# A change to a kernel

A Trainium2 kernel in Tile. Each change is traced through the code before it is run; then its result is given, and at the end why.

## The inputs

From the reference program:

~~~python
D_MODEL = 2048
BATCH = 1
SEQ = 256
DEPTH = 1
MIX_WIDTH = D_MODEL
ATTN_WIDTH = MIX_WIDTH // 2
CONV_WIDTH = MIX_WIDTH - ATTN_WIDTH
HEAD_DIM = 128
N_HEADS = ATTN_WIDTH // HEAD_DIM
CONV_GROUP = 128
N_CONV_GROUPS = CONV_WIDTH // CONV_GROUP
CONV_K = 3
IN_WIDTH = 3 * ATTN_WIDTH + 3 * CONV_WIDTH
MOBA_BLOCK = 256
MOBA_TOPK = 3
Q_CHUNK = 32
D_FF = 5632
FFN_CONV_K = 3
EPS = 1e-6
NEG_INF = -1e30
kernel_name = "hybrid_moba_shortconv_convffn_block"
_drawn_inputs = setup_inputs
def setup_inputs(seed: int = 0) -> dict:
    key = jax.random.key(seed)
    ks = jax.random.split(key, 20)
    f32 = jnp.float32
    nrm = lambda k, shape, s: jax.random.normal(k, shape, f32) * s
    gain = lambda k, shape: 1.0 + 0.02 * jax.random.normal(k, shape, f32)
    return {
        "x": jax.random.normal(ks[0], (BATCH, SEQ, D_MODEL), f32),
        "c": jax.random.normal(ks[1], (BATCH, D_MODEL), f32),
        "w_ada": nrm(ks[2], (DEPTH, D_MODEL, 6 * D_MODEL), 0.5 * D_MODEL ** -0.5),
        "b_ada": nrm(ks[3], (DEPTH, 6 * D_MODEL), 0.02),
        "norm1_g": gain(ks[4], (DEPTH, D_MODEL)),
        "w_in": nrm(ks[5], (DEPTH, D_MODEL, IN_WIDTH), D_MODEL ** -0.5),
        "q_norm_g": gain(ks[6], (DEPTH, HEAD_DIM)),
        "k_norm_g": gain(ks[7], (DEPTH, HEAD_DIM)),
        "conv_w": nrm(ks[8], (DEPTH, CONV_K, CONV_WIDTH), CONV_K ** -0.5),
        "conv_b": nrm(ks[9], (DEPTH, CONV_WIDTH), 0.02),
        "attn_out_g": gain(ks[10], (DEPTH, ATTN_WIDTH)),
        "conv_out_g": gain(ks[11], (DEPTH, CONV_WIDTH)),
        "w_out": nrm(ks[12], (DEPTH, MIX_WIDTH, D_MODEL), MIX_WIDTH ** -0.5),
        "norm2_g": gain(ks[13], (DEPTH, D_MODEL)),
        "w_ffn_up": nrm(ks[14], (DEPTH, D_MODEL, 2 * D_FF), D_MODEL ** -0.5),
        "ffn_conv_w": nrm(ks[15], (DEPTH, FFN_CONV_K, 2 * D_FF), FFN_CONV_K ** -0.5),
        "ffn_conv_b": nrm(ks[16], (DEPTH, 2 * D_FF), 0.02),
        "w_ffn_down": nrm(ks[17], (DEPTH, D_FF, D_MODEL), D_FF ** -0.5),
    }
def setup_inputs(seed=0):
    import zlib
    import numpy as np
    out = dict(_drawn_inputs(seed))
    spreads = {}
    factors = {'norm1_g': 7.366,
     'q_norm_g': 8.0,
     'k_norm_g': 8.0,
     'conv_b': 8.0,
     'attn_out_g': 8.0,
     'conv_out_g': 8.0,
     'norm2_g': 8.0,
     'ffn_conv_b': 8.0}
    for name, (base, spread) in spreads.items():
        noise = np.random.default_rng([zlib.crc32(name.encode()), seed]).standard_normal(out[name].shape)
        drawn = base * np.exp(spread * noise) if base else spread * noise
        out[name] = __import__('jax').numpy.asarray(drawn.astype(out[name].dtype))
    for name, factor in factors.items():
        out[name] = (out[name] * factor).astype(out[name].dtype)
    return out
~~~

## The kernel

This version passes the check below. Parts that the changes do not touch are left out, as marked.

~~~python
from contextlib import ExitStack
import concourse.bass as bass
import concourse.tile as tile
from concourse import mybir
from concourse.masks import make_identity
from concourse._compat import with_exitstack
F32 = mybir.dt.float32
F32R = mybir.dt.float32r
AF = mybir.ActivationFunctionType
ALU = mybir.AluOpType
AX = mybir.AxisListType
P = 128
D = 2048
S = 256
NK = D // P
ATT = 1024
HD = 128
NH = 8
DFF = 5632
EPS = 1e-6
SCALE = HD ** -0.5
NEG = -1e30
SH1, SC1, G1, SH2, SC2, G2 = range(6)
CFG = {'plan': [['a', 0, 6], ['b', 0, 6],
          ['x', [6, 7, 8, 9, 10, 11, 12, 13, 14, 15, 16, 17, 18, 19, 20, 21],
           [[0, 1, 2, 3], [4, 5, 6, 7], [8, 9, 10, 11]], [[0, 'A'], [1, 'A'], [0, 'B'], [1, 'B']],
           [[1, 2, 3], [1, 2, 3], [1, 2, 3], [1, 2, 3], [1, 2, 3], [1, 2, 3], [1, 2, 3], [1, 2, 3], [1, 2, 3],
            [1, 2, 3], [1, 2, 3], [1, 2, 3], [1, 2, 3], [1, 2, 3], [1, 2, 3], [1, 2, 3]]]],
 'last': 12,
 'gate_rows': [24, 28, 32, 36, 40, 44, 48, 52, 56, 60, 64, 68, 72, 76, 80, 84],
 'unit_act': [0, 1, 2, 3, 4, 5, 6, 7],
 'join': [[-8, -6], [4, 6]],
 'ada': [[0, 2, 256, False, 0, 5], [2, 0, 2048, False, 26, 22], [5, 0, 2048, False, 40, 32],
         [0, 8, 512, True, 11, 12], [3, 8, 512, False, 55, 7], [4, 0, 1024, False, 23, 22], [0, 4, 512, True, 4, 6],
         [0, 12, 512, False, 17, 4], [1, 4, 512, False, 3, 7], [4, 12, 512, False, 67, 8], [1, 8, 1024, False, 9, 8],
         [1, 2, 256, True, 1, 2], [4, 8, 512, False, 64, 8], [3, 0, 1024, False, 46, 10]],
 'bufs': [42, 6, 6, 3, 3],
 'turns': [['c', 0, 2], ['v', 0, 2], ['g', 0, 2], ['x', 0, 2], ['q', 0, 2], ['q', 2, 4], ['c', 2, 4], ['k', 0, 4],
           ['g', 2, 4], ['x', 2, 4], ['x', 4, 8], ['v', 2, 4], ['g1', 4, 8], ['k1', 4, 8], ['v0', 4, 8], ['c', 4, 8],
           ['g0', 4, 8], ['v1', 4, 8], ['q1', 4, 8], ['q0', 4, 16], ['k0', 4, 8], ['k0', 8, 16], ['v0', 8, 16],
           ['q1', 8, 12], ['q1', 12, 16], ['k1', 8, 16], ['v1', 8, 16], ['c0', 8, 16], ['x0', 8, 16], ['g0', 8, 16],
           ['x1', 8, 16], ['c1', 8, 16], ['g1', 8, 16]],
 'fill': [[3, 12]],
 'fill_at': [0, 14, 11],
 'tr3': 0,
 'keep': {},
 'taps': [1, 0, 22],
 'sslag': 1,
 'split': 8,
 'heads': [2, 8, 8, 4, 5, 5, 4, 4],
 'head_steps': [1, 1, 2, 3, 5],
 'conv': [[1, 3, 3, 3, 5, 8, 8, 8], [1, 2, 3, 2, 2, 3, 5, 5]],
 'qk': [[3, 5], [3, 7]],
 'norms': [52, 55],
 'x1': 47,
 'fcols': 14,
 'vload': 17,
 'slag': [[1, 3], [8, 12]],
 'hold': [1, 1, 0],
 'evac': [1, 1, 1],
 'sq': [5, 8, 2],
 'tr': [4, 7, 3],
 'part': 2,
 'up': [0, 1, 3],
 'gate': [7, 8, 14, 15],
 'cls': {'add': 2,
         'h2_rest': 1,
         'att_n': 1,
         'qk_norm': 0,
         'out_norm': 0,
         'cols': -1,
         'conv_q': 0,
         'att_q': -1,
         'up_gate': 2,
         'hold_a': 2,
         'spread': 1,
         'conv_m': 0,
         'ffn_cols': 0,
         'h_chunks': 1,
         'evac_a': 2,
         'evac_down': 0,
         'conv_p': 1,
         'up_conv': 2,
         'att_p': 0,
         'ss_part': 0,
         'up_sum': -1,
         'sq_out': -1,
         'att_s': -1,
         'tr_out': 1,
         'evac': 1,
         'qk_stat': 2,
         'load_x': 1,
         'att_t': 0,
         'att_o': 2,
         'gate_down': -1,
         'conv_g': 2,
         'conv_c': -1,
         'evac_in': 0,
         'qk_root': 0,
         'evac_out': -1,
         'bias': -1,
         'add_bias': -1,
         'up_silu': 2,
         'ss_cols': -1,
         'sum_rows': 1,
         'evac_sum': -1,
         'join_load': 1,
         'join_sum': 2},
 'up0': [[1, 2, 4], [0, 3, 4], [0, 2, 2], [0, 1, 3], [2, 2, 4], [2, 4, 6]],
 'la': 2,
 'near': 3,
 'h2_wide': 12,
 'direct': 4,
 'spill': [8, 3],
 'back': [2, 3, 8, 9],
 'x_first': [1, 2, 3, 4, 6, 8, 9, 10, 11, 12, 13, 14, 18, 20, 21, 22, 26, 27, 30, 31, 34, 37, 42, 43, 44, 45, 47, 48,
             49, 50, 51, 53, 56, 60, 61, 62, 65, 66, 67, 69, 74, 80, 82],
 'h_act': True,
 'h_lag': 0,
 'hi_late': [1, 2, 3, 9, 11, 12, 17, 18, 19, 20, 22, 23, 28, 30, 31, 39, 42, 44, 45, 47, 49, 51, 53, 54, 56, 57, 59,
             61, 65, 66, 70, 71, 72, 76, 77, 78, 79, 80, 82, 83],
 'first_hi': True,
 'cut': [4, 4, 4, 4, 4],
 'fold': 3,
 'twos': [],
 'part_lead': [4, 3, 2],
 'far': None,
 'sums_lead': 2,
 'sums_after': True}
@with_exitstack
def tile_block(
    ctx: ExitStack,
    tc: tile.TileContext,
    x, c, w_ada, b_ada, norm1_g, w_in, q_norm_g, k_norm_g, conv_w, conv_b,
    attn_out_g, conv_out_g, w_out, norm2_g, w_up, fcw, fcb, w_down, out,
):
    nc = tc.nc
    mm = nc.tensor.matmul
    act = nc.scalar.activation
    V = nc.vector
    const = ctx.enter_context(tc.tile_pool(name="const", bufs=1))
    sb = ctx.enter_context(tc.tile_pool(name="sb", bufs=1))
    ps = ctx.enter_context(tc.tile_pool(name="ps", bufs=1, space=bass.MemoryType.PSUM))
    ctx.enter_context(tc.manual_schedule())
    def bank(name):
        return ps.tile([P, 512], F32, tag="b", bufs=8, name=name)
    N_T2K, N_T1K, N_RAW, N_HL, N_T4K = CFG["bufs"]
    def t2k(name, dt=F32):
        return sb.tile([P, 512], dt, tag="t2k", bufs=N_T2K, name=name)
    def t1k(name, dt=F32):
        return sb.tile([P, 256], dt, tag="t1k", bufs=N_T1K, name=name)
    def small(n, name):
        return sb.tile([P, n], F32, tag="small", bufs=16, name=name, padded_shape=[P, 32])
    def t4k(name, dt=F32):
        return sb.tile([P, 1024], dt, tag="t4k", bufs=N_T4K, name=name)
    def rows(t, srcs, queue):
        at = 0
        for src, r in srcs:
            queue.dma_start(t[at:at + r, :], src)
            at += r
    def by_p(v):
        return v.rearrange("(r p) -> r p", p=P)
    vcb = t1k("vcb")
    vc, vb, nb = vcb[:, :P], vcb[:, P:], 112
    rows(vc, [(by_p(c[0]), 16)], nc.scalar)
    rows(vb[16:], [(by_p(b_ada[0]), 96)], nc.scalar)
    ident = const.tile([P, P], F32, name="ident")
    make_identity(nc, ident)
    ones = const.tile([P, P], F32, name="ones")
    nc.vector.memset(ones, 1.0)
    onesr = const.tile([P, P], F32R, name="onesr")
    V.tensor_copy(onesr, ones)
    mask = const.tile([P, P], F32, name="mask")
    nc.gpsimd.memset(mask, 0.0)
    nc.gpsimd.affine_select(out=mask, in_=mask, compare_op=ALU.is_ge, fill=NEG, base=0,
                            pattern=[[-1, P]], channel_multiplier=1)
    maskb, identb = (const.tile([P, P], mybir.dt.bfloat16, name=n) for n in ("maskb", "identb"))
    V.tensor_copy(maskb, mask)
    V.tensor_copy(identb, ident)
    rows(vb, [(by_p(norm1_g[0]), 16)], nc.gpsimd)
    def to_cols(v, n, name):
        p = bank("pv_" + name)
        nc.tensor.transpose(p[:, :n], v[:n, :], ident[:n, :n])
        t = const.tile([P, n], F32, name=name)
        act(t, p[:, :n], AF.Copy)
        return t
    def rsqrt_a(ss, n, scale):
        m, t = small(n, "rsm"), small(n, "rst")
        V.tensor_scalar(m, ss, scale, EPS, op0=ALU.mult, op1=ALU.add)
        act(t, m, AF.Sqrt)
        return m, t
    def rsqrt_b(r, m, t):
        V.reciprocal(out=r, in_=t)
        V.scalar_tensor_tensor(out=t, in0=r, scalar=-0.5, in1=r, op0=ALU.mult, op1=ALU.mult)
        V.tensor_tensor(out=t, in0=t, in1=m, op=ALU.mult)
        V.scalar_tensor_tensor(out=r, in0=t, scalar=1.5, in1=r, op0=ALU.add, op1=ALU.mult)
    def rsqrt(r, ss, n, scale):
        rsqrt_b(r, *rsqrt_a(ss, n, scale))
    pending, ready = [], []
    def want(issue, key=None):
        pending.append((issue, key))
    def load_next():
        if not pending:
            return
        issue, key = pending.pop(0)
        if isinstance(issue, Ada):
            issue.home()
            return
        t = sb.tile([P, 4, 512], F32, tag="raw", bufs=N_RAW, name="raw")
        issue(t)
        ready.append((key, t))
    def take(key):
        n = [k for k, _ in ready].index(key)
        return ready.pop(n)[1]
    def w_load(w, k0, nk, cols):
        def issue(t):
            if len(cols) == 1:
                a, n = cols[0]
                nc.sync.dma_start(
                    t[:, :nk, :n], w[0, k0 * P:(k0 + nk) * P, a:a + n].rearrange("(k p) f -> p k f", p=P))
            else:
                at = 0
                for a, n in cols:
                    nc.sync.dma_start(
                        t[:, :nk, at:at + n],
                        w[0, k0 * P:(k0 + nk) * P, a:a + n].rearrange("(k p) f -> p k f", p=P))
                    at += n
        return issue
    splits, halfway = [], []
    held = []
    def weight_sums(n):
        t = take(("w", n))
        V.tensor_tensor(out=t[:, 1::2], in0=t[:, 1:3], in1=t[:, 3:4].to_broadcast([P, 2, 512]), op=ALU.add)
        V.tensor_tensor(out=t[:, 2], in0=t[:, 1], in1=t[:, 2], op=ALU.add)
        V.tensor_tensor(out=t[:, 0], in0=t[:, 0], in1=t[:, 2], op=ALU.add)
        held.append(t)
    def split_hi(i, gate=None):
        half = slots[i][1]
        t = held.pop(0) if half == "B" else take(("w", i))
        n = {"A": 3, "B": 4}.get(half, half)
        if gate is not None:
            w = t[:, :n]
            V.tensor_tensor(out=w, in0=w, in1=gB[gate].unsqueeze(1).to_broadcast([P, n, 512]), op=ALU.mult)
        hi = sb.tile([P, 4, 512], F32R, tag="hi", bufs=N_HL, name="hi")
        act(hi[:, :n], t[:, :n], AF.Copy)
        halfway.append((t, hi, n))
    def split_lo():
        t, hi, n = halfway.pop(0)
        lo = sb.tile([P, 4, 512], F32R, tag="lo", bufs=N_HL, name="lo")
        V.tensor_tensor(out=lo[:, :n], in0=t[:, :n], in1=hi[:, :n].bitcast(F32), op=ALU.subtract)
        splits.append((hi, lo))
        load_next()
    csil = const.tile([P, NK], F32, name="csil")
    crep = const.tile([P, NK, 32], F32, name="crep")
    A1 = const.tile([P, NK], F32, name="A1")
    B1 = const.tile([P, NK], F32, name="B1")
    A2 = const.tile([P, NK], F32, name="A2")
    B2 = const.tile([P, NK], F32, name="B2")
    class Ada:
        def __init__(self, part, c0, n, pe):
            self.part, self.c0, self.n, self.pe = part, c0, n, pe
            self.rows = 2048 // n
            self.tiles = NK // self.rows
            self.nch = n // P
            self.acc = None
            self.two = []
        def want(self, r):
            a = self.part * D + self.c0 * P
            k0 = r * self.rows
            def issue(t):
                nc.sync.dma_start(self.view(t), w_ada[0, k0 * P:(k0 + self.rows) * P, a:a + self.n]
                                  .rearrange("(k p) f -> p k f", p=P))
            return issue
        def home(self):
            what = f"ada{self.part}_{self.c0}"
            self.acc = sb.tile([P, 4, 512], F32, tag="raw", bufs=N_RAW, name=what).rearrange("p a b -> p (a b)")
            nc.gpsimd.memset(self.acc, 0.0)
            a = self.part * D + self.c0 * P
            nc.gpsimd.dma_start(self.acc[0:1, :], b_ada[0:1, a:a + self.n])
        def view(self, t):
            return t.rearrange("p a b -> p (a b)").rearrange("p (k f) -> p k f", f=self.n)
        def consume(self, r):
            t = self.view(take((self, r)))
            if r == 0 and self.acc is None:
                what = f"ada{self.part}_{self.c0}"
                self.acc = (bank(what) if self.pe else t4k(what) if self.n > 512 else t2k(what))[:, :self.n]
            for j in range(self.rows):
                i = self.rows * r + j
                if self.pe:
                    q = 32 * (j % 4)
                    mm(self.acc[q:q + 32, :], crep[:, i, :], t[:, j, :],
                       start=(r == 0 and j < 4), stop=(r == self.tiles - 1 and j >= self.rows - 4),
                       tile_position=(0, q))
                elif i == 0 and self.n <= 1024:
                    V.tensor_scalar(self.acc, t[:, j, :], csil[:, i:i + 1], None, op0=ALU.mult)
                else:
                    V.scalar_tensor_tensor(out=self.acc, in0=t[:, j, :], scalar=csil[:, i:i + 1],
                                           in1=self.acc, op0=ALU.mult, op1=ALU.add)
            load_next()
        def gate(self):
            return self.part in (G1, G2)
        def evac(self):
            if self.pe:
                ev = t2k(f"adae{self.part}_{self.c0}")[:, :self.n]
                act(ev, self.acc, AF.Copy)
                self.acc = ev
        def sum_rows(self):
            p = bank(f"adab{self.part}")
            for j in range(4):
                q = slice(32 * j, 32 * j + 32)
                mm(p[q, :], ones[:, :32], self.acc[:, 512 * j:512 * j + 512], start=True, stop=True,
                   tile_position=(0, 32 * j))
            r = t2k(f"adar{self.part}")
            act(r, p, AF.Copy)
            for j in range(4):
                nc.gpsimd.dma_start(gsum[self.part == G2:(self.part == G2) + 1, 512 * j:512 * j + 512],
                                    r[32 * j:32 * j + 1, :])
        def spread(self):
            i = int(self.part == G2)
            nc.gpsimd.dma_start(self.acc, gsum[i:i + 1, :].to_broadcast([P, D]))
            for f in range(4):
                gB[self.part, f] = self.acc[:, 512 * f:512 * f + 512]
# ... lines 323 to 349 left out
    gsum = nc.dram_tensor("gate_sums", (2, D), F32, kind="Internal").ap()
    gB = {}
    slots, tasks, extra = [], {}, {}
    def at(i, f, *a):
        tasks.setdefault(i, []).append((CFG["cls"].get(f.__name__, 0), f, a))
# ... lines 355 to 359 left out
    QK = ["q0", "k0", "v0", "q1", "k1", "v1"]
    CV = ["c0", "x0", "g0", "c1", "x1", "g1"]
    COL = {"q0": 0, "q1": 1, "k0": 2, "k1": 3, "v0": 4, "v1": 5, "g0": 6, "g1": 7, "c0": 8, "c1": 9,
           "x0": 10, "x1": 11}
    def halves(v):
        return v[:, :256], v[:, 256:]
# ... lines 366 to 381 left out
    def evac_in(f):
        if in_last.get(f) == now[0]:
            done.add(f)
        for t in range(2):
            p = mainp[f][t]
            if (f, t) not in pacc:
                pacc[f, t] = t2k(f"pa_{f}{t}")
                act(pacc[f, t], p, AF.Copy)
            else:
                V.tensor_tensor(out=pacc[f, t], in0=p, in1=pacc[f, t], op=ALU.add)
    in_last = {}
    slots_begun = []
    def pair_load(k, f):
        def issue(t):
            n = 1 if not slots_begun else 2
            slots_begun.append(f)
            for j in range(0, 2, n):
                nc.sync.dma_start(t.rearrange("p (k h) f -> p k (h f)", k=2)[:, j:j + n],
                                  w_in[0, (k + j) * P:(k + j + n) * P, COL[f] * 512:COL[f] * 512 + 1024]
                                  .rearrange("(k p) f -> p k f", p=P))
        return issue
# ... lines 403 to 415 left out
        def near(f, d):
            u = uses[f]
            n = u.index(i) + d
            return 0 <= n < len(u) and abs(u[n] - i) <= CFG["keep"].get(f, CFG["near"])
        def go(hi, lo, fs=fs, k=k, new=[not near(f, -1) for f in fs], end=[not near(f, 1) for f in fs]):
            m = 4 // len(fs)
            for h, f in enumerate(fs):
                mm_tok(f, hi[:, h::len(fs)], lo[:, h::len(fs)], [hT[k + j] for j in range(m)], m, new[h], end[h])
        def go_first(hi, lo, fs=fs, end=[not near(f, 1) for f in fs]):
            for f in fs:
                mainp[f] = [bank(f"m{f}{t}") for t in range(2)]
            for low in (False, True):
                for k in range(2):
                    for h, f in enumerate(fs):
                        for v in hT[k][:1 if low else 2]:
                            for t in range(2):
                                mm(mainp[f][t], v[:, t * P:(t + 1) * P], (lo if low else hi)[:, 2 * k + h],
                                   start=k == 0 and not low and v is hT[k][0], stop=low and k == 1 and end[0])
# ... lines 434 to 440 left out
    N_IN = len(slots)
    mixT = {}
    x1, x1T = {}, {}
    ss2 = const.tile([P, 4, 2], F32, name="ss2")
    rAC = {}
    def load_x():
        for t in range(2):
            for f in range(4):
                x1[t, f] = t2k(f"x1_{t}{f}")
                nc.sync.dma_start(x1[t, f], x[0, t * P:(t + 1) * P, f * 512:(f + 1) * 512])
    def evac_a(f):
        done.add("ea")
        for t in range(2):
            y = t2k(f"y{f}{t}")
            V.scalar_tensor_tensor(out=y, in0=mainp["A", f][t], scalar=rAC["A"][:, t:t + 1], in1=gB[G1, f],
                                   op0=ALU.mult, op1=ALU.mult)
            V.tensor_tensor(out=x1[t, f], in0=y, in1=x1[t, f], op=ALU.add)
    ya = {}
    def hold_a(f):
        assert ("A", f) in done
        for t in range(2):
            ya[t, f] = t2k(f"y{f}{t}")
            act(ya[t, f], mainp["A", f][t], AF.Copy, scale=rAC["A"][:, t:t + 1])
    def evac_out(f):
        assert ("C", f) in done
        done.add(f"ev{f}")
        for t in range(2):
            y = ya[t, f]
            V.scalar_tensor_tensor(out=y, in0=mainp["C", f][t], scalar=rAC["C"][:, t:t + 1], in1=y,
                                   op0=ALU.mult, op1=ALU.add)
            V.tensor_tensor(out=y, in0=y, in1=gB[G1, f], op=ALU.mult)
            V.tensor_tensor(out=x1[t, f], in0=y, in1=x1[t, f], op=ALU.add)
    def sq_out(f):
        assert f"ev{f}" in done
        done.add(f"sq{f}")
        for t in range(2):
            act(t2k("x1s"), x1[t, f], AF.Square, accum_out=ss2[:, f, t:t + 1])
    def rows_of(t, f):
        return out[0, t * P:(t + 1) * P, f * 512:(f + 1) * 512]
    def spill(f):
        assert f"sq{f}" in done and f"tr{f}" in done
        for t in range(2):
            nc.scalar.dma_start(rows_of(t, f), x1.pop((t, f)))
    def unspill(f):
        for t in range(2):
            x1[t, f] = t2k(f"x1_{t}{f}")
            nc.sync.dma_start(x1[t, f], rows_of(t, f))
    def tr_out(f):
        assert f"ev{f}" in done
        done.add(f"tr{f}")
        for h in range(2):
            p = bank(f"x1t{f}{h}")
            for k in range(2):
                for t in range(2):
                    nc.tensor.transpose(p[:, k * 256 + t * P:k * 256 + (t + 1) * P],
                                        x1[t, f][:, (2 * h + k) * P:(2 * h + k + 1) * P], ident)
            x1T[f * 2 + h] = t2k(f"x1T{f}{h}")
            act(x1T[f * 2 + h], p, AF.Copy)
    def ss_part():
        assert {"sq0", "sq1", "sq2"} <= done
        done.add("part")
        V.tensor_reduce(out=ss2[:, 3], in_=ss2[:, :3].rearrange("p f t -> p t f"), axis=AX.X, op=ALU.add)
        V.tensor_scalar(ss2[:, 3], ss2[:, 3], 1.0 / D, EPS, op0=ALU.mult, op1=ALU.add)
        act(small(2, "pre"), ss2[:, 3], AF.Sqrt)
    seq = [(g, part, k) for part, k0 in (("A", 0), ("C", 8)) for k in (k0, k0 + 4) for g in (0, 1)]
    seq += [(g, part, k) for g in (2, 3) for part, k0 in (("A", 0), ("C", 8)) for k in (k0, k0 + 4)]
    for n, (f, part, k) in enumerate(seq):
        def go(hi, lo, part=part, f=f, k=k, tf=n == len(seq) - 1):
            mm_tok((part, f), hi, lo, [mixT[k + j] for j in range(4)], 4, k % 8 == 0, k % 8 == 4, tf, (part, f) == ("C", 3))
            if k % 8 == 4:
                done.add((part, f))
# ... lines 512 to 522 left out
    N_OUT = len(slots)
# ... lines 524 to 531 left out
        def one(t, s, i):
            V.scalar_tensor_tensor(out=y[t][:, s], in0=g[i][:, :s.stop - s.start], scalar=r[:, t:t + 1], in1=gB[G1, f][:, s],
                                   op0=ALU.mult, op1=ALU.mult)
            if i == 2:
                V.scalar_tensor_tensor(out=ss2[:, 3, 1:2], in0=q[:, 1:2], scalar=1.0 / D, in1=ss2[:, 3, 1:2],
                                       op0=ALU.mult, op1=ALU.add)
            V.tensor_tensor(out=x1[t, f][:, s], in0=y[t][:, s], in1=x1[t, f][:, s], op=ALU.add)
            act(t2k("x1s")[:, s], x1[t, f][:, s], AF.Square, accum_out=q[:, i:i + 1])
        def root(t, i):
            V.scalar_tensor_tensor(out=m[:, t:t + 1], in0=q[:, i:i + 1], scalar=1.0 / D, in1=ss2[:, 3, t:t + 1],
                                   op0=ALU.mult, op1=ALU.add)
            act(nrm["t"][:, t:t + 1], m[:, t:t + 1], AF.Sqrt)
# ... lines 544 to 551 left out
    def diag(t):
        r = nrm["r"][:, t:t + 1]
        rsqrt_b(r, nrm["m"][:, t:t + 1], nrm["t"][:, t:t + 1])
        nrm["d", t] = t1k("n2d")[:, :P]
        V.tensor_scalar(nrm["d", t], ident, r, None, op0=ALU.mult)
# ... lines 557 to 571 left out
    def h2_rest(ks):
        h2_chunks(ks, rB[0])
    def h2_chunks(ks, rB):
        assert all((part, c) in done for part in (SC2, SH2) for c in ks)
# ... lines 576 to 608 left out
    def pair(t):
        return t.rearrange("p (k t) -> p k t", k=2)
# ... lines 611 to 634 left out
    def up_sum(grp, one):
# ... lines 636 to 655 left out
        else:
            for a, b in zip(ub[grp], c):
                V.tensor_tensor(out=a, in0=a, in1=b, op=ALU.add)
        del zp[grp]
    def up_conv(grp):
        uy[grp] = [t2k(f"uy{grp}") for _ in range(2)]
        for w in range(2):
            conv3(ub[grp][w], uy[grp][w], fcols[:3], fcols[3], w * 44 + 2 * grp, CFG["taps"][1] if grp < CFG["taps"][2] else 0)
        del ub[grp]
    def up_silu(grp):
        act(uy[grp][0], uy[grp][0], AF.Silu)
    gW, gS, gA, gU = {}, {}, {}, {}
    def part_s(grp):
        g, q = gW[grp], t2k(f"gs{grp}")
        gv, qv = (v.rearrange("p (b t) -> p b t", b=4) for v in (g, q))
        V.tensor_tensor(out=qv[:, :2], in0=gv[:, 1:3], in1=gv[:, 3:4].to_broadcast([P, 2, P]), op=ALU.subtract)
        V.tensor_tensor(out=qv[:, 2], in0=gv[:, 2], in1=qv[:, 0], op=ALU.add)
        V.tensor_tensor(out=gv[:, 3], in0=gv[:, 0], in1=qv[:, 2], op=ALU.subtract)
        act(qv[:, 3], gv[:, 1], AF.Copy)
        gS[grp] = q
    rounded = {}
    def part_hi(grp, half):
        g = gS[grp] if half == "B" else gW[grp]
        rounded[grp] = t2k(f"gh{grp}", F32R)
        act(rounded[grp], g, AF.Copy)
    def part_lo(grp, half):
        g = gS.pop(grp) if half == "B" else gW.pop(grp)
        hi, lo = rounded.pop(grp), t2k(f"gl{grp}", F32R)
        V.tensor_tensor(out=lo, in0=g, in1=hi.bitcast(F32), op=ALU.subtract)
        v = [(hi[:, j * P:(j + 1) * P], lo[:, j * P:(j + 1) * P]) for j in range(4)]
        if half == "A":
            gA[grp] = v[0], v[3], v[2]
        elif half == "B":
            gU[grp] = v[3], v[1], v[2], v[0]
        else:
            for j in range(2):
                gT[2 * grp + j] = (hi[:, j * 256:(j + 1) * 256], lo[:, j * 256:(j + 1) * 256])
    def up_gate(grp):
        g, u = uy.pop(grp)
        V.tensor_tensor(out=g, in0=g, in1=u, op=ALU.mult)
        gW[grp] = g
    dacc = {}
    gated = {}
    def fold(f):
        return f >= CFG["fold"]
    def evac_down(f):
        assert f"gd{f}" in done
        for t in range(2):
            y = t2k(f"d{f}{t}")
            w = 256 if f == 3 and t == 1 else 512
            for h in range(0, 512, w):
# ... lines 707 to 709 left out
                    V.tensor_tensor(out=y[:, s], in0=p[:, :w], in1=x1[t, f][:, s], op=ALU.add)
                else:
                    V.tensor_tensor(out=y[:, s], in0=p[:, :w], in1=gB[G2, f][:, s], op=ALU.mult)
                    V.tensor_tensor(out=y[:, s], in0=y[:, s], in1=x1[t, f][:, s], op=ALU.add)
                nc.sync.dma_start(rows_of(t, f)[:, s], y[:, s])
    def gate_down(f):
        done.add(f"gd{f}")
        for t in range(2):
            V.tensor_tensor(out=dacc[t, f], in0=dacc[t, f], in1=gB[G2, f], op=ALU.mult)
            V.tensor_tensor(out=x1[t, f], in0=dacc[t, f], in1=x1[t, f], op=ALU.add)
    scr = nc.dram_tensor("down_sums", (2, 8, P, 512), F32, kind="Internal").ap()
    begun, summed = set(), set()
    def evac_sum(seg, cp, j):
        p, y = mainp["U", seg, cp][j], t2k("pu")
        if j in CFG["unit_act"]:
            act(y, p, AF.Copy)
        else:
            V.tensor_copy(y, p)
        if (cp, j) in summed:
            nc.gpsimd.dma_start(scr[cp, j], y, accum_op=ALU.add)
        else:
            nc.gpsimd.dma_start(scr[cp, j], y)
        summed.add((cp, j))
    joined = {}
    def join_load(cp):
        joined[cp] = [t2k("ju") if (cp, j) in summed else None for j in range(8)]
        for j, y in enumerate(joined[cp]):
            if y is not None:
                nc.sync.dma_start(y, scr[cp, j])
    def join_sum(cp):
        p2, q3, p1, q4, q7, q6, q5, x22 = joined.pop(cp)
        sub, add = ALU.subtract, ALU.add
        if p1 is not None:
            for o, x, y, f in ((q6, q6, p1, sub), (p2, p2, p1, add), (q7, q6, q7, sub), (q6, q6, q5, sub),
                               (q4, q4, q7, sub), (q7, q7, q5, sub), (q3, q3, q6, add)):
                V.tensor_tensor(out=o, in0=x, in1=y, op=f)
            if x22 is None:
                x22 = q7
            else:
                V.tensor_tensor(out=x22, in0=x22, in1=q7, op=add)
        for t, n, y in ((0, 0, p2), (0, 1, q3), (1, 0, q4), (1, 1, x22)):
            dacc[t, 2 * cp + n] = y
    STD = {(0, 0): 0, (0, 1): 1, (1, 0): 3, (1, 1): 7}
    USE = {"s": (0, 1, 3, 7), "A": (0, 1, 2), "B": (3, 4, 5, 6)}
    def down_std(seg, cp, grp, ends):
        def go(hi, lo):
            for low in (False, True):
                for k in range(2):
                    for n in range(2):
                        for t in range(2):
                            j = STD[t, n]
                            key = seg, cp, j
                            a, b = (v[:, t * P:(t + 1) * P] for v in gT[2 * grp + k])
                            if low:
                                mm(bank_of(key), a, lo[:, 2 * k + n], start=False, stop=j in ends and k == 1)
                            else:
                                mm(bank_of(key), a, hi[:, 2 * k + n], start=key not in begun, stop=False)
                                begun.add(key)
                                mm(bank_of(key), b, hi[:, 2 * k + n], start=False, stop=False)
        return go
    def down_unit(seg, cp, grp, half, ends):
        def go(hi, lo):
            st = (gU if half == "B" else gA)[grp]
            for low in (False, True):
                for n, j in enumerate(USE[half]):
                    key, (a, b) = (seg, cp, j), st[n]
                    if low:
                        mm(bank_of(key), a, lo[:, n], start=False, stop=j in ends)
                    else:
                        mm(bank_of(key), a, hi[:, n], start=key not in begun, stop=False)
                        begun.add(key)
                        mm(bank_of(key), b, hi[:, n], start=False, stop=False)
        return go
    def bank_of(key):
        seg, cp, j = key
        m = mainp.setdefault(("U", seg, cp), {})
        if j not in m:
            m[j] = bank(f"u{j}")
        return m[j]
    UNITS = {grp for ph in CFG["plan"] if ph[0] == "x" for batch in ph[2] for grp in batch}
    def pair_w(grp, cp, half=None):
        def issue(t):
            if half == "A":
                w = w_down[0, :, cp * 1024:(cp + 1) * 1024]
                nc.sync.dma_start(t[:, :2].rearrange("p a b -> p (a b)"), w[2 * grp * P:(2 * grp + 1) * P])
                nc.sync.dma_start(t[:, 2], w[(2 * grp + 1) * P:(2 * grp + 2) * P, :512])
                return
            nc.sync.dma_start(t.rearrange("p (k h) f -> p k (h f)", k=2),
                              w_down[0, 2 * grp * P:(2 * grp + 2) * P, cp * 1024:(cp + 1) * 1024]
                              .rearrange("(k p) f -> p k f", p=P))
        return issue
    cut = [CFG["split"]]
    UP_SLOTS, LATE = [], set()
    def up_slots(grp, ka, kb, one, hold, between=None):
        for k in range(ka, kb, 4):
            def go(hi, lo, k=k):
                if k == ka:
                    zp[grp] = [bank(f"z{grp}_{ft}") for ft in range(4)]
                begins, ends = k == ka, k + 4 == kb
                order = [(j, ft) for j in range(4) for ft in range(4)]
                if kb - ka == NK and (begins or ends):
                    order = [(j, ft) for ft in range(4) for j in range(4)]
                if one:
                    for j in range(4):
                        for ft in range(4):
                            o, a = zp[grp][ft][:, :256], slice(ft * P, (ft + 1) * P)
                            for w, v in ((hi, 0), (hi, 1), (lo, 0)):
                                mm(o, w[:, j, a], h2T[k + j][:, v * 256:v * 256 + 256],
                                   start=begins and j == 0 and w is hi and not v,
                                   stop=ends and j == 3 and w is lo)
                    return
                wide = [e + (1,) for e in order]
                low = [e + (0,) for e in order]
                if begins and ends:
                    run = wide[:4] + low + wide[4:]
                elif begins or between or not ends and k // 4 % 2 == 0:
                    run = wide + low
                else:
                    run = low + wide
                for j, ft, w in run:
                    late = run[-1][2] == 0
                    if w:
                        mm(zp[grp][ft], hi[:, j, ft * P:(ft + 1) * P], h2T[k + j],
                           start=begins and j == 0, stop=ends and j == 3 and not late)
                    else:
                        mm(zp[grp][ft][:, :256], lo[:, j, ft * P:(ft + 1) * P], h2T[k + j][:, :256],
                           start=False, stop=ends and j == 3 and late)
            UP_SLOTS.append(len(slots))
            slots.append((w_load(w_up, k, 4, [(grp * 256, 256), (DFF + grp * 256, 256)]), 4, go))
            if k + 4 == kb:
                at(len(slots), up_sum, grp, one)
            if between:
                between(k // 4)
        if kb == NK:
            lag = CFG["up0"][grp] if grp < len(CFG["up0"]) else [0, 1, 1] if grp == 21 else CFG["up"]
            for n, f in zip(lag, (up_conv, up_silu, up_gate)):
                at(UP_SLOTS[-1] + 1 + hold + n, f, grp)
    def half_slot(seg, cp, half, grp, end):
        n = len(slots)
        if not cp:
            ls, lh, ll = CFG["part_lead"]
            if half == "A":
                at(n - ls, part_s, grp)
            at(n - lh, part_hi, grp, half)
            at(n - ll, part_lo, grp, half)
        slots.append((pair_w(grp, cp, half), half, down_unit(seg, cp, grp, half, USE[half] if end else ())))
        if end:
            LATE.add(len(slots))
            for j in USE[half]:
                at(len(slots), evac_sum, seg, cp, j)
    for n, (what, *a) in enumerate(CFG["plan"]):
        if what == "x":
            ups, batches, sets, places = a
            todo = [(b, cp, half, grp, grp == batch[-1]) for b, batch in enumerate(batches)
                    for cp, half in sets for grp in batch]
            for i, grp in enumerate(ups):
                def between(k):
                    for m in range(places[i].count(k)):
                        if todo:
                            half_slot(*todo.pop(0))
                up_slots(grp, 0, NK, False, 0, between)
            assert not todo
            continue
        for grp in range(*a):
            ka, kb = {"a": (0, CFG["split"]), "b": (CFG["split"], NK), "u": (0, NK)}[what]
            up_slots(grp, ka, kb, what == "a" and grp < CFG["direct"], 0)
    for f in range(4):
        at(len(slots) + CFG["gate"][f], gate_down, f)
        at(len(slots) + CFG["back"][f], unspill, f)
    for cp in range(2):
        at(len(slots) + CFG["join"][cp][0], join_load, cp)
        at(len(slots) + CFG["join"][cp][1], join_sum, cp)
    ka, kb = 2 * CFG["last"], DFF // P
    parts = []
    for f in range(0, 4, 2):
        k = ka
        for n in CFG["cut"]:
            parts += [(f, k, n), (f + 1, k, n)]
            k += n
        assert k == kb
    LAST0 = len(slots)
    for grp in range(CFG["last"], DFF // P // 2):
        n = len(slots) + next(i for i, (f, k, m) in enumerate(parts) if k <= 2 * grp < k + m)
        ls, lh, ll = CFG["part_lead"]
        at(n - lh, part_hi, grp, "s")
        at(n - ll, part_lo, grp, "s")
    for f, k, n in parts:
        def go(hi, lo, f=f, k=k, n=n):
            last = k + n == kb
            mm_tok(("D", f), hi, lo, [gT[k + j] for j in range(n)], n, k == ka, last, last, f == 3)
        if fold(f):
            gated[len(slots)] = (G2, f)
        slots.append((w_load(w_down, k, n, [(f * 512, 512)]), n, go))
        if k + n == kb:
            at(len(slots), evac_down, f)
    ready_at = {}
    def spread_loads(g, a, span, late=0):
        for r in range(g.tiles):
            s = a + (r // 2 * 2 if (g.part, g.c0) in CFG["twos"] else r) * span // g.tiles
            if g.part == G2:
                s = UP_SLOTS[CFG["gate_rows"][r]]
            extra.setdefault(s, []).append((g, r))
        at(s + 1, g.evac)
        s += late
        if g.gate():
            assert g.n == D
            at(s + CFG["slag"][g.part == G2][0], g.sum_rows)
            at(s + CFG["slag"][g.part == G2][1], g.spread)
        else:
            at(s + 2, g.cols)
        ready_at.update({(g.part, g.c0 + k): s + 2 for k in range(g.nch)})
    ada_init = [Ada(SC1, 0, 256, True), Ada(SH1, 0, 256, True)]
    def h_chunks(ks):
        assert all((part, k) in done for k in ks for part in (SC1, SH1))
        for k in ks[::2]:
            t, hi, lo = t2k("hf"), t2k(f"h{k}", F32R), t2k(f"hl{k}", F32R)
            for j in range(2):
                s = slice(j * 256, (j + 1) * 256)
                act(t[:, s], xnT[k // 2][:, s], AF.Identity, scale=A1[:, k + j:k + j + 1], bias=B1[:, k + j:k + j + 1])
                hT[k + j] = hi[:, s], lo[:, s]
            act(hi, t, AF.Copy)
            V.tensor_tensor(out=lo, in0=t, in1=hi.bitcast(F32), op=ALU.subtract)
    fill = []
    for part, c0 in CFG["fill"]:
        g = Ada(part, c0, 512, True)
        fill += [(g, r) for r in range(g.tiles)]
    n0, n1, n2 = CFG["fill_at"]
    extra.setdefault(N_OUT - 1, []).extend(fill[:n0])
    fill_a, fill_b = fill[n0:n0 + n1], fill[n0 + n1:n0 + n1 + n2]
    for i, (g, r) in enumerate(fill):
        if i >= n0 + n1 + n2:
            extra.setdefault(N_OUT + (i - n0 - n1 - n2) // 2, []).append((g, r))
        if r == g.tiles - 1:
            a = N_OUT + 1 + max(0, (i - n0 - n1 - n2) // 2)
            at(a, g.evac)
            at(a + 1, g.cols)
            ready_at.update({(g.part, g.c0 + k): a + 1 for k in range(4)})
    for part, c0, n, pe, a, span, *late in CFG["ada"]:
        spread_loads(Ada(part, c0, n, pe), a, span, *late)
    by_slot = {}
    for k in range(2, NK):
        by_slot.setdefault(max(ready_at[SC1, k], ready_at[SH1, k]) + CFG["h_lag"], []).append(k)
    for i, ks in by_slot.items():
        at(i, h_chunks, ks)
    for k in range(cut[0], NK, 4):
        at(max(N_OUT + 1, *(ready_at[part, k + j] + 1 for part in (SC2, SH2) for j in range(4))),
           h2_rest, range(k, k + 4))
    ssq = const.tile([P, 32], F32, name="ssq")
    rqk = const.tile([P, 32], F32, name="rqk")
    ssA = const.tile([P, 2], F32, name="ssA")
    def col(which, t, h):
        return (h // 4) * 16 + (0 if which == "q" else 8) + t * 4 + h % 4
    def qk_stat(f):
        which, half = f[0], int(f[1])
        done.add(f + "s")
        assert f in done
        for t in range(2):
            y = t2k("sqj")
            for j in range(4):
                i = col(which, t, 4 * half + j)
                act(y[:, j * P:(j + 1) * P], pacc[f, t][:, j * P:(j + 1) * P], AF.Square,
                    accum_out=ssq[:, i:i + 1])
    def qk_rs(half):
        return ssq[:, 16 * half:16 * half + 16], rqk[:, 16 * half:16 * half + 16]
    rs = {}
    def qk_root(half):
        assert f"q{half}s" in done and f"k{half}s" in done
        rs[half] = rsqrt_a(qk_rs(half)[0], 16, 1.0 / HD)
    def qk_norm(half):
        rsqrt_b(qk_rs(half)[1], *rs[half])
        done.add(f"qk{half}")
        i = col("q", 0, 4 * half)
        V.tensor_scalar(rqk[:, i:i + 8], rqk[:, i:i + 8], SCALE, None, op0=ALU.mult)
        for t in range(2):
            i = col("k", t, 4 * half)
            for j in range(4):
                y = pacc[f"k{half}", t][:, j * HD:(j + 1) * HD]
                act(y, y, AF.Copy, scale=rqk[:, i + j:i + j + 1])
    att = {}
    ssC = const.tile([P, 2], F32, name="ssC")
    def att_t(h):
        assert f"qk{h // 4}" in done
        p = bank(f"at{h}")
        for i, w in enumerate("qk"):
            for t in range(2):
                nc.tensor.transpose(p[:, i * 256 + t * P:i * 256 + (t + 1) * P],
                                    pacc[f"{w}{h // 4}", t][:, (h % 4) * P:(h % 4 + 1) * P], ident)
        qT, kT = t1k("qT"), t1k("kT")
        act(qT, p[:, :256], AF.Copy, scale=gain["q"])
        act(kT, p[:, 256:], AF.Copy, scale=gain["k"])
        att[h] = [qT, kT]
    def att_s(h):
        qT, kT = att[h]
        p = bank(f"as{h}")
        mm(p[:, :128], qT[:, :128], kT[:, :128], start=True, stop=False)
        mm(p[:, :128], identb, maskb, start=False, stop=True)
        mm(p[:, 128:384], qT[:, 128:], kT, start=True, stop=False)
        mm(p[:, 256:384], identb, maskb, start=False, stop=True)
        s = t2k("s")[:, :384]
        m, z = small(2, "m"), small(2, "z")
        V.reduce_max(out=m[:, 0:1], in_=p[:, :128], axis=AX.X)
        V.reduce_max(out=m[:, 1:2], in_=p[:, 128:384], axis=AX.X)
        i, j = (col("q", t, h) for t in range(2))
        V.scalar_tensor_tensor(out=m, in0=m, scalar=-1.0, in1=rqk[:, i:j + 1:j - i], op0=ALU.mult, op1=ALU.mult)
        act(s[:, :128], p[:, :128], AF.Exp, bias=m[:, 0:1], scale=rqk[:, i:i + 1], accum_out=z[:, 0:1])
        act(s[:, 128:], p[:, 128:384], AF.Exp, bias=m[:, 1:2], scale=rqk[:, j:j + 1], accum_out=z[:, 1:2])
        att[h] = s, z, h
    def att_n(h):
        s, z, _ = att[h]
        r = small(2, "r")
        V.reciprocal(out=r, in_=z)
        act(s[:, :128], s[:, :128], AF.Copy, scale=r[:, 0:1])
        act(s[:, 128:], s[:, 128:], AF.Copy, scale=r[:, 1:2])
        att[h] = (s,)
    def att_p(h):
        s, = att[h]
        p = bank(f"ap{h}")
        for j in range(3):
            nc.tensor.transpose(p[:, j * P:(j + 1) * P], s[:, j * P:(j + 1) * P], ident)
        pt = t2k("pt")[:, :384]
        act(pt, p[:, :384], AF.Copy)
        att[h] = pt, None, None, None
    def att_o(h):
        assert f"v{h // 4}" in done
        pt, *_, none = att[h]
        assert none is None and len(_) == 2
        p = bank(f"ao{h}")
        v = [pacc[f"v{h // 4}", t][:, (h % 4) * P:(h % 4 + 1) * P] for t in range(2)]
        mm(p[:, :256], v[0], pt[:, :256], start=True, stop=False)
        mm(p[:, 128:256], v[1], pt[:, 256:], start=False, stop=True)
        both = h // 2 in two
        if not both:
            two[h // 2] = t2k("my"), t2k("sq")
        y, q = two[h // 2]
        one = slice(h % 2 * 256, h % 2 * 256 + 256)
        act(y[:, one], p[:, :256], AF.Copy, scale=gain["A"][:, h:h + 1])
        act(q[:, one], p[:, :256], AF.Square)
        if both:
            hi, lo = t2k("mixh", F32R), t2k("mixl", F32R)
            act(hi, y, AF.Copy)
            V.tensor_tensor(out=lo, in0=y, in1=hi.bitcast(F32), op=ALU.subtract)
            for j, s in enumerate((slice(0, 256), slice(256, 512))):
                mixT[h // 2 * 2 + j] = hi[:, s], lo[:, s]
    sums, two = {}, {}
    def ss_cols(w):
        p = bank("ss" + w)
        n = sums[w].shape[1] // 256
        for t in range(2):
            for j in range(n):
                a = j * 256 + t * P
                mm(p[:, t:t + 1], sums[w][:, a:a + P], ones[:, 0:1], start=j == 0, stop=j == n - 1)
        V.tensor_copy(ssA if w == "A" else ssC, p[:, :2])
        done.add("ss" + w)
    def add_square(w, q, first, last):
        if first:
            sums[w] = q
            return
        V.tensor_tensor(out=sums[w], in0=sums[w], in1=q, op=ALU.add)
        if last:
            if CFG["sslag"]:
                at(now[0] + CFG["sslag"], ss_cols, w)
            else:
                ss_cols(w)
    def att_q(h):
        assert h % 2 and h in mixT and h - 1 in mixT
        done.update((f"ss{h - 1}", f"ss{h}"))
        add_square("A", two[h // 2][1], len([1 for g in range(8) if f"ss{g}" in done]) == 2,
                   all(f"ss{g}" in done for g in range(8)))
    def out_norm(w, s):
        assert "ss" + w in done
        r = const.tile([P, 2], F32, name="r" + w)
        rsqrt(r, s, 2, 1.0 / ATT)
        rAC[w] = r
    for half in range(2):
        for w in "qk":
            at(in_last[f"{w}{half}"], qk_stat, f"{w}{half}")
        i = max(in_last[f"{w}{half}"] for w in "qk")
        at(i + CFG["qk"][half][0], qk_root, half)
        at(i + CFG["qk"][half][1], qk_norm, half)
        n = i + CFG["qk"][half][1]
        for j in range(4):
            h = 4 * half + j
            for i, f in zip([0] + CFG["head_steps"], (att_t, att_s, att_n, att_p, att_o, att_q)):
                if f is not att_q:
                    at(n + CFG["heads"][h] + i, f, h)
                elif j % 2:
                    at(n + max(CFG["heads"][h - 1:h + 1]) + i, f, h)
    at(CFG["norms"][0], out_norm, "A", ssA)
    cv, cq = {}, {}
    def conv_p(half):
        assert f"c{half}" in done and f"x{half}" in done
        done.add(f"p{half}")
        for t in range(2):
            a, b = pacc[f"c{half}", t], pacc[f"x{half}", t]
            V.tensor_tensor(out=a, in0=a, in1=b, op=ALU.mult)
    def tr_tok(f, h):
        p = bank(f"tr{f}{h}")
        for k in range(2):
            for t in range(2):
                nc.tensor.transpose(p[:, k * 256 + t * P:k * 256 + (t + 1) * P],
                                    pacc[f, t][:, (2 * h + k) * P:(2 * h + k + 1) * P], ident)
        return p
    def conv_c(half, h):
        assert f"p{half}" in done
        p, c = t2k("cp"), t2k("cv")
        act(p, tr_tok(f"c{half}", h), AF.Copy)
        i = 4 * half + 2 * h
        conv3(p, c, gain["cw"], gain["cb"], i, CFG["taps"][0])
        cv[half, h] = c
    def conv_g(half, h):
        assert f"g{half}" in done
        done.add(f"gm{half}{h}")
        V.tensor_tensor(out=cv[half, h], in0=tr_tok(f"g{half}", h), in1=cv[half, h], op=ALU.mult)
    def conv_m(half, h):
        assert f"gm{half}{h}" in done
        c = cv.pop((half, h))
        hi, lo, y = t2k("mixh", F32R), t2k("mixl", F32R), t2k("my")
        for k in range(2):
            i, s = 4 * half + 2 * h + k, slice(k * 256, (k + 1) * 256)
            act(y[:, s], c[:, s], AF.Copy, scale=gain["C"][:, i:i + 1])
            mixT[8 + i] = hi[:, s], lo[:, s]
        act(hi, y, AF.Copy)
        act(c, c, AF.Square)
        V.tensor_tensor(out=lo, in0=y, in1=hi.bitcast(F32), op=ALU.subtract)
        cq[half, h] = c
    def conv_q(half):
        done.add(f"cq{half}")
        for h in range(2):
            add_square("C", cq.pop((half, h)), half == 0 and h == 0, half == 1 and h == 1)
# ... lines 1139 to 1151 left out
    LA = CFG["la"]
    consume = []
    FAR = CFG["far"]
    def ahead(i):
        a, b = (n + LA + (FAR is not None and n > FAR) for n in (i, i + 1))
        return [n for n in range(a, b) if n < len(slots)]
# ... lines 1158 to 1173 left out
    for t in range(2):
        r = sb.tile([P, 4, 512], F32, tag="hi", bufs=N_HL, name="xr").rearrange("p a b -> p (a b)")
# ... lines 1176 to 1183 left out
    junk = sb.tile([P, 4, 512], F32, tag="lo", bufs=N_HL, name="j1").rearrange("p a b -> p (a b)")
# ... lines 1185 to 1187 left out
    def xn_tr(*js, ts=(0, 1)):
        for t in ts:
            for j in js:
                if j not in xnP:
                    xnP[j] = bank(f"xn{j}")
                for k in range(2):
                    nc.tensor.transpose(xnP[j][:, k * 256 + t * P:k * 256 + (t + 1) * P],
                                        xr[t][:, (2 * j + k) * P:(2 * j + k + 1) * P], ident)
# ... lines 1196 to 1209 left out
    def xn_norm(*js):
        for j in js:
            xnT[j] = t2k(f"xnT{j}")
            V.tensor_tensor(out=xnT[j].rearrange("p (k t) -> p k t", k=2), in0=xnP.pop(j).rearrange("p (k t) -> p k t", k=2),
                            in1=rT.unsqueeze(1).to_broadcast([P, 2, 256]), op=ALU.mult)
# ... lines 1215 to 1226 left out
    hi, lo = (sb.tile([P, 4, 512], F32R, tag=g, bufs=N_HL, name=g) for g in ("hi", "lo"))
# ... lines 1228 to 1253 left out
    def load_v():
        v1, vf = t1k("v1")[:, :P], t2k("vf")
        rows(v1, [(by_p(norm2_g[0]), 16), (conv_w[0].rearrange("k (r p) -> (k r) p", p=P), 24),
                  (by_p(conv_b[0]), 8), (by_p(attn_out_g[0]), 8), (by_p(conv_out_g[0]), 8),
                  (q_norm_g, 1), (k_norm_g, 1)], nc.gpsimd)
        vecs.append(v1)
        for k, src in enumerate((fcw[0, 0], fcw[0, 1], fcw[0, 2], fcb[0])):
            vecs.append(vf[:, k * P:(k + 1) * P])
            rows(vecs[-1], [(by_p(src), 88)], nc.gpsimd)
    fcols, gain = [], {}
    def ffn_cols():
        v1c = to_cols(vecs[0], 66, "v1c")
        gain.update(n2=v1c[:, 0:16], cw=[v1c[:, 16 + 8 * k:24 + 8 * k] for k in range(3)], cb=v1c[:, 40:48],
                    A=v1c[:, 48:56], C=v1c[:, 56:64], q=v1c[:, 64:65], k=v1c[:, 65:66])
        for k, v in enumerate(vecs[1:]):
            fcols.append(to_cols(v, 88, f"fc{k}"))
# ... lines 1270 to 1308 left out
_INS = ['x', 'c', 'w_ada', 'b_ada', 'norm1_g', 'w_in', 'q_norm_g', 'k_norm_g', 'conv_w', 'conv_b',
        'attn_out_g', 'conv_out_g', 'w_out', 'norm2_g', 'w_ffn_up', 'ffn_conv_w', 'ffn_conv_b',
        'w_ffn_down']
_OUTS = [((1, 256, 2048), 'float32')]
def kernel(**inputs):
# ... lines 1314 to 1320 left out
    for name in _INS:
        a = _np.ascontiguousarray(inputs[name])
        arrays[f"in_{name}_dram"] = a
        args.append(nc.dram_tensor(f"in_{name}_dram", a.shape, _mybir.dt.from_np(a.dtype), kind="ExternalInput").ap())
    for i, (shape, dtype) in enumerate(_OUTS):
        dt = _mybir.dt.from_np(_np.dtype(dtype))
        args.append(nc.dram_tensor(f"out_{i}_dram", shape, dt, kind="ExternalOutput").ap())
# ... lines 1328 to 1333 left out
~~~

## The check

Each version is built for the chip and then run in the instruction-level simulator with its race detector on. The run must end, and the outputs must be finite and agree with the reference within bounds. A version can fail by a data race, a semaphore race, a deadlock, NaN or inf, wrong values, a read of memory that it has not written, or a refusal by the build. The simulator fills memory that was never written with NaN and refuses most reads of bytes that still belong to an earlier tile. Tile gives a tile its slot at its first write; tiles of one tag take their slots in the order in which the code first writes them, while other ready work may be reordered; a deadlock over slots is found when the kernel is built.

## Change 1, to the kernel above

~~~diff
--- before.py
+++ after.py
@@ -24,10 +24,10 @@
 CFG = {'plan': [['a', 0, 6], ['b', 0, 6],
           ['x', [6, 7, 8, 9, 10, 11, 12, 13, 14, 15, 16, 17, 18, 19, 20, 21],
            [[0, 1, 2, 3], [4, 5, 6, 7], [8, 9, 10, 11]], [[0, 'A'], [1, 'A'], [0, 'B'], [1, 'B']],
-           [[1, 2, 3], [1, 2, 3], [1, 2, 3], [1, 2, 3], [1, 2, 3], [1, 2, 3], [1, 2, 3], [1, 2, 3], [1, 2, 3],
-            [1, 2, 3], [1, 2, 3], [1, 2, 3], [1, 2, 3], [1, 2, 3], [1, 2, 3], [1, 2, 3]]]],
+           [[0, 0, 1, 1, 2, 2, 3, 3], [1, 3], [1, 3], [1, 3], [1, 3], [0, 0, 1, 1, 2, 2, 3, 3], [1, 3], [1, 3],
+            [1, 3], [1, 3], [0, 0, 1, 1, 2, 2, 3, 3], [1, 3], [1, 3], [1, 3], [1, 3], []]]],
  'last': 12,
- 'gate_rows': [24, 28, 32, 36, 40, 44, 48, 52, 56, 60, 64, 68, 72, 76, 80, 84],
+ 'gate_rows': [25, 26, 27, 28, 30, 31, 32, 34, 36, 45, 46, 47, 48, 66, 67, 68],
  'unit_act': [0, 1, 2, 3, 4, 5, 6, 7],
  'join': [[-8, -6], [4, 6]],
  'ada': [[0, 2, 256, False, 0, 5], [2, 0, 2048, False, 26, 22], [5, 0, 2048, False, 40, 32],
~~~

### Trace

1. Diff, hunk by hunk.
 - `places` (fourth list of the 'x' plan entry): decides after which up-slot quarter k//4 each `half_slot` is appended. It touches slot indices, the `u` banks (tag "b"), and the times of `part_s/part_hi/part_lo` and `evac_sum`.
 - `gate_rows`: indices into `UP_SLOTS` where the 16 rows of Ada part 5 (G2) are consumed. It moves `sum_rows` (one bank of tag "b") and `spread`.

2. Does `assert not todo` hold? `todo` has 3 batches × 4 sets × 4 groups = 48 entries. The new lists give three rows of 8 (24), twelve of [1, 3] (24) and one empty: 48. There are 16 lists for 16 ups. Batch 0 fills i=0..4, batch 1 fills i=5..9, batch 2 fills i=10..14. The assertion holds.

3. Are operands ready for the earlier halves? Let the x phase begin at slot X0.
 - The first halves fall at X0+1 (grp 0), X0+2 (grp 1), X0+4 (grp 2), X0+5 (grp 3).
 - `part_lead` [4, 3, 2] puts `part_s` at X0-3, X0-2, X0 and X0+1.
 - Each 'b' group has two slots, so the last up slots of grps 0..3 are X0-11, X0-9, X0-7, X0-5. With `up0`, `up_gate` lands at X0-6, X0-4, X0-4 and X0-1.
 - Each gate precedes its `part_s`. Batches 1 and 2 use groups finished several groups earlier.

4. Set boundaries: does a new set open next to one not yet evacuated? In an 8-row, a set ends with the second half at k=1 or k=3; in [1, 3] rows, with the half at k=3 of every second group. The next slot is always an up slot, and `evac_sum` is placed there. No two sets meet in adjacent half slots. That closes the question for `u` banks against `u` banks.

5. Pressure on t2k: batches are consumed slightly earlier than before (5 groups each rather than 5.33), so fewer `gW` tiles wait. The total cannot be formed from the printed lines.

6. `gate_rows`: 16 ascending values for `g.tiles` = 16 (n=2048, rows=1). `UP_SLOTS` has 12 'a' entries, 12 'b' entries, then 4 per x group, so index 24+4i+k. The first, 25, is i=0, k=1; a middle one, 36, is i=3, k=0; the last, 68, is i=11, k=0. `gB[G2]` is ready earlier than before, which suits `gate_down`.

7. `at(s + CFG["slag"][g.part == G2][0], g.sum_rows)` uses slag 8, with s = `UP_SLOTS[68]` and no `late`. Counting slots with [1, 3] rows:
 - i=11: s k0, s+1 k1, s+2 half, s+3 k2, s+4 k3, s+5 half;
 - i=12: s+6 k0, s+7 k1, s+8 half, s+9 k2, s+10 k3, s+11 half.
 So `sum_rows` falls at s+8, inside group 18's accumulation. Formerly s was `UP_SLOTS[84]` (i=15), and s+8 was the second slot of the final down phase, after the x groups had closed.

8. Which banks are held at s+8? `bank` has `bufs=8`.
 - By i=10, 40 halves have been used. Entries 40..43 are batch 2, cp 0, 'B', grps 8..11, at s+2, s+5, s+8, s+11. `USE["B"]` is (3, 4, 5, 6): four banks written from s+2, with `evac_sum` only at s+12.
 - `zp[18]` takes four banks at s+6; its last matmuls are at s+10 and `up_sum` is put at s+11.
 That is 4 + 4 = 8. `sum_rows` calls `bank(f"adab{self.part}")`, a ninth.

9. Can any of the eight be freed first? The z banks need the matmuls of k2 and k3 (s+9, s+10), and the u banks need the half at s+11. All are TensorE work coming later in code than the `sum_rows` matmul, which cannot write without a slot. `tc.manual_schedule()` is in force, and the Trainium skill's PSUM page says matmuls start and complete in program order. Whether tasks of s+8 come before or after that slot's `go` (the loop is left out) changes nothing, since the z and u sets are open on both sides. A wait cycle follows: `sum_rows` waits for a bank, whose release waits for PE work behind it.

10. Rest: `spread` at s+12 reads `gsum` after the sums, in the old order. The interplay of raw loads lies partly in left-out lines.

11. Weighing: the ninth bank at s+8 is structural and independent of timing. Only freedom to hoist the later z matmuls over `sum_rows` would avoid it, and the manual schedule speaks against that. The forecast is a slot deadlock, found by the build.

Verdict before the run: it deadlocks (chance of passing: 10 in 100).

### Result

The version deadlocked.

~~~text
DeadlockException: Deadlock detected!
Tile adab5_8633 (needed by I-8634, InstMatmult from kernel.py::311) is waiting for a slot of tag 'b' of pool 'ps' (bufs=8); all of that tag's slots are held by u3_8399, u4_8402, u5_8405, u6_8408, z18_0_8552, z18_1_8553, z18_2_8554, z18_3_8555.
Tile raw_8668 (needed by I-8669, InstDMACopy from kernel.py::224) is waiting for a slot of tag 'raw' (without tag= or offset=, a tile's tag is its name) of pool 'sb' (bufs=6); all of that tag's slots are held by ada5_0_5100, raw_8460, raw_8513, raw_8548, raw_8592, raw_8646.
If the tiles on a line above must be live at the same time, raise bufs= for their tag or give some of them another tag.
  line 1328, in kernel: with _tile.TileContext(nc) as tc:
~~~

## Trying a fix

Steps 7 to 9 already found this: `adab5_8633` is the ninth bank. `u3_8399`, `u4_8402`, `u5_8405`, `u6_8408` and `z18_0_8552` to `z18_3_8555` hold all eight slots of tag `b`. The line of `raw_8668` is likely the same stall backed up into weight loads. The G2 sum needs a slot between B sets.

~~~diff
--- before.py
+++ after.py
@@ -56,5 +56,5 @@
  'fcols': 14,
  'vload': 17,
- 'slag': [[1, 3], [8, 12]],
+ 'slag': [[1, 3], [13, 17]],
  'hold': [1, 1, 0],
  'evac': [1, 1, 1],
~~~

At s+12 `evac_sum` empties the four u banks while group 19 takes four z banks; the next B half comes at s+14. At s+13 `sum_rows` therefore finds room, and its Copy returns the bank. `spread` at s+17 stays after the sums and before `gate_down`, at s+35 or later. Risks are the t2k total with one `adar5` tile, and a raw cycle of its own that the bank fault hid; both rest partly on left-out lines. Chance of passing: 84 in 100.

The patched version passed the check.

The run confirms that a bank is free at s+13 and that no raw cycle of its own remained. It does not test other gate rows, and the patched version was not run on a chip. The patch cures the fault and keeps both lists of the change. It gives up a sum eight slots after the last row: the two gate tasks come five slots later. The remark on `raw_8668` and two risks rested partly on left-out lines.

## Why change 1 failed

The deciding rule comes from the code: `bufs=8` for `bank`, with `tc.manual_schedule()` in force. A task may take a bank only where no open sets fill the tag and wait for TensorE work behind it. Before the change s was `UP_SLOTS[84]`, so s+8 was LAST0+1, after every `z` and `u` set.

On a chip. The build stops while the instructions are being ordered, so no program exists and nothing reaches a chip.

The trace in hindsight. Steps 7 and 8 decided it, and step 9 closed the cycle; the result bears them out.

Recounted and sound: 48 halves, index 68 as i=11, entries 40 to 43 on s+2, s+5, s+8, s+11, and the old s+8 as LAST0+1.

Step 11, "Only freedom to hoist the later z matmuls", does not hold: `up_sum` and `evac_sum` write t2k tiles later in code than the sum's own `adar5`, and tiles of one tag take their slots in code order, so hoisting TensorE work alone would free no bank.

Step 10 left the raw loads open. The patched version passed with the same lists and only the gate tasks moved, so the loads were no second fault.

To carry over. When a task that takes a PSUM bank is scheduled relative to a moved index, recount its slot and every bank of that tag still open there, including accumulations whose remaining matmuls come later in the code.
